# A change to a kernel

A Trainium2 kernel in Tile. Each change is traced through the code before it is run; then its result is given, and at the end why.

## The reference

~~~python
import jax, jax.numpy as jnp
from jax import lax
import numpy as np
D_MODEL = 1024
BATCH = 1
SEQ = 2048
DEPTH = 1
N_META = 16
ATT_HEADS = 16
HEAD_DIM = 64
ATT_WIDTH = ATT_HEADS * HEAD_DIM
POOL_WINDOWS = (2, 4, 8, 16)
POOL_GROUPS = len(POOL_WINDOWS)
POOL_WIDTH = D_MODEL
POOL_GROUP_WIDTH = POOL_WIDTH // POOL_GROUPS
MIX_WIDTH = ATT_WIDTH + POOL_WIDTH
Q_BLOCK = 128
LN_EPS = 1e-5
DEEPNORM_ALPHA = (2.0 * DEPTH) ** 0.25
DEEPNORM_BETA = (8.0 * DEPTH) ** -0.25
SPLITS = (ATT_WIDTH, 2 * ATT_WIDTH, 3 * ATT_WIDTH, 3 * ATT_WIDTH + ATT_HEADS,
          4 * ATT_WIDTH + ATT_HEADS, 4 * ATT_WIDTH + ATT_HEADS + POOL_WIDTH)
IN_COLS = 4 * ATT_WIDTH + ATT_HEADS + 2 * POOL_WIDTH
kernel_name = 'hybrid_fox_pool_deepnorm_layer'
def layer_norm(x, g, b):
    x32 = x.astype(jnp.float32)
    mu = jnp.mean(x32, axis=-1, keepdims=True)
    var = jnp.mean(jnp.square(x32 - mu), axis=-1, keepdims=True)
    y = (x32 - mu) * lax.rsqrt(var + LN_EPS) * g.astype(jnp.float32) + b.astype(jnp.float32)
    return y.astype(x.dtype)
def forgetting_attention(q, k, v, f_logit, b_forget):
    B, L, _ = q.shape
    q = q.reshape(B, L, ATT_HEADS, HEAD_DIM)
    k = k.reshape(B, L, ATT_HEADS, HEAD_DIM)
    v = v.reshape(B, L, ATT_HEADS, HEAD_DIM)
    log_f = jax.nn.log_sigmoid(f_logit.astype(jnp.float32) + b_forget.astype(jnp.float32))
    c = jnp.cumsum(log_f, axis=1)
    c_k = jnp.transpose(c, (0, 2, 1))
    key_pos = jnp.arange(L)
    scale = HEAD_DIM ** -0.5
    def attend(q_blk, c_blk, q_pos):
        s = jnp.einsum('bqhd,bkhd->bhqk', q_blk, k).astype(jnp.float32) * scale
        s = s + jnp.transpose(c_blk, (0, 2, 1))[..., :, None] - c_k[:, :, None, :]
        mask = key_pos[None, :] <= q_pos[:, None]
        s = jnp.where(mask[None, None], s, -jnp.inf)
        p = jax.nn.softmax(s, axis=-1).astype(v.dtype)
        return jnp.einsum('bhqk,bkhd->bqhd', p, v)
    o_meta = attend(q[:, :N_META], c[:, :N_META], jnp.arange(N_META))
    n_blk = (L - N_META) // Q_BLOCK
    q_blocks = jnp.moveaxis(q[:, N_META:].reshape(B, n_blk, Q_BLOCK, ATT_HEADS, HEAD_DIM), 1, 0)
    c_blocks = jnp.moveaxis(c[:, N_META:].reshape(B, n_blk, Q_BLOCK, ATT_HEADS), 1, 0)
    pos_blocks = (N_META + jnp.arange(n_blk * Q_BLOCK)).reshape(n_blk, Q_BLOCK)
    o_real = lax.map(lambda args: attend(*args), (q_blocks, c_blocks, pos_blocks))
    o_real = jnp.moveaxis(o_real, 0, 1).reshape(B, n_blk * Q_BLOCK, ATT_HEADS, HEAD_DIM)
    o = jnp.concatenate([o_meta, o_real], axis=1)
    return o.reshape(B, L, ATT_WIDTH)
def multiscale_pool(u, w_pool, pool_scale):
    B, L, _ = u.shape
    u32 = u.astype(jnp.float32)
    cs = jnp.pad(jnp.cumsum(u32, axis=1), ((0, 0), (1, 0), (0, 0)))
    t = jnp.arange(L)
    outs = []
    for gi, w in enumerate(POOL_WINDOWS):
        sl = slice(gi * POOL_GROUP_WIDTH, (gi + 1) * POOL_GROUP_WIDTH)
        csg = cs[:, :, sl]
        hi = csg[:, 1:]
        lo = jnp.pad(csg[:, :L + 1 - w], ((0, 0), (w - 1, 0), (0, 0)))
        cnt = jnp.minimum(t + 1, w).astype(jnp.float32)[None, :, None]
        outs.append((hi - lo) / cnt - u32[:, :, sl])
    d = jnp.stack(outs, axis=2)
    y = jnp.einsum('blgc,gce->blge', d, w_pool.astype(jnp.float32))
    y = y.reshape(B, L, POOL_WIDTH) * pool_scale.astype(jnp.float32)
    return y.astype(u.dtype)
def hybrid_layer(x, w_in, b_forget, w_pool, pool_scale, w_out, ln_g, ln_b):
    h = jnp.einsum('bld,dc->blc', x, w_in)
    q, k, v, f_logit, g_att, u, g_pool = jnp.split(h, SPLITS, axis=-1)
    a = forgetting_attention(q, k, v, f_logit, b_forget) * jax.nn.silu(g_att)
    p = multiscale_pool(u, w_pool, pool_scale) * jax.nn.silu(g_pool)
    y = jnp.einsum('blc,cd->bld', jnp.concatenate([a, p], axis=-1), w_out)
    return layer_norm(DEEPNORM_ALPHA * x + y, ln_g, ln_b)
def setup_inputs(seed: int = 0) -> dict:
    key = jax.random.key(seed)
    ks = jax.random.split(key, 13)
    f32 = jnp.float32
    x = jax.random.normal(ks[0], (BATCH, SEQ, D_MODEL), f32)
    meta_tokens = jax.random.normal(ks[1], (N_META, D_MODEL), f32)
    ln_in_g = 1.0 + 0.02 * jax.random.normal(ks[2], (D_MODEL,), f32)
    ln_in_b = 0.02 * jax.random.normal(ks[3], (D_MODEL,), f32)
    w_in = jax.random.normal(ks[4], (DEPTH, D_MODEL, IN_COLS), f32) * D_MODEL ** -0.5
    b_forget = (jnp.linspace(1.0, 6.0, ATT_HEADS, dtype=f32)[None, :]
                + 0.1 * jax.random.normal(ks[5], (DEPTH, ATT_HEADS), f32))
    w_pool = jax.random.normal(ks[6], (DEPTH, POOL_GROUPS, POOL_GROUP_WIDTH, POOL_GROUP_WIDTH), f32) * POOL_GROUP_WIDTH ** -0.5
    pool_scale = 1.0 + 0.1 * jax.random.normal(ks[7], (DEPTH, POOL_WIDTH), f32)
    w_out = jax.random.normal(ks[8], (DEPTH, MIX_WIDTH, D_MODEL), f32) * (MIX_WIDTH ** -0.5 * DEEPNORM_BETA)
    ln_g = 1.0 + 0.02 * jax.random.normal(ks[9], (DEPTH, D_MODEL), f32)
    ln_b = 0.02 * jax.random.normal(ks[10], (DEPTH, D_MODEL), f32)
    return {'x': x, 'meta_tokens': meta_tokens, 'ln_in_g': ln_in_g, 'ln_in_b': ln_in_b,
            'w_in': w_in, 'b_forget': b_forget, 'w_pool': w_pool, 'pool_scale': pool_scale,
            'w_out': w_out, 'ln_g': ln_g, 'ln_b': ln_b}
def reference(x, meta_tokens, ln_in_g, ln_in_b, w_in, b_forget, w_pool, pool_scale, w_out, ln_g, ln_b):
    B = x.shape[0]
    meta = jnp.broadcast_to(meta_tokens[None].astype(x.dtype), (B, N_META, D_MODEL))
    h = jnp.concatenate([meta, x], axis=1)
    h = layer_norm(h, ln_in_g, ln_in_b)
    for layer in range(DEPTH):
        h = hybrid_layer(h, w_in[layer], b_forget[layer], w_pool[layer], pool_scale[layer],
                         w_out[layer], ln_g[layer], ln_b[layer])
    return h[:, N_META:]
_drawn_inputs = setup_inputs
def setup_inputs(seed=0):
    import zlib
    import numpy as np
    out = dict(_drawn_inputs(seed))
    spreads = {}
    factors = {'meta_tokens': 8.0,
     'ln_in_g': 2.731,
     'ln_in_b': 2.931,
     'pool_scale': 3.182,
     'ln_g': 2.85,
     'ln_b': 2.921}
    for name, (base, spread) in spreads.items():
        noise = np.random.default_rng([zlib.crc32(name.encode()), seed]).standard_normal(out[name].shape)
        drawn = base * np.exp(spread * noise) if base else spread * noise
        out[name] = __import__('jax').numpy.asarray(drawn.astype(out[name].dtype))
    for name, factor in factors.items():
        out[name] = (out[name] * factor).astype(out[name].dtype)
    return out
~~~

## The kernel

This version passes the check below. Parts that the changes do not touch are left out, as marked.

~~~python
from collections import deque
from contextlib import ExitStack
import concourse.bass as bass
import concourse.tile as tile
from concourse import mybir
from concourse._compat import with_exitstack
from concourse.masks import make_identity
F32 = mybir.dt.float32
F32R = mybir.dt.float32r
BF16 = mybir.dt.bfloat16
AF = mybir.ActivationFunctionType
ALU = mybir.AluOpType
AX = mybir.AxisListType
P = 128
NM = 16
T = 2048
L = NM + T
D = 1024
KT = D // P
H = 16
DH = 64
NKT = 17
NEG = -1.0e30
EPS = 1e-5
ALPHA = 2.0 ** 0.25
WINDOWS = (2, 4, 8, 16)
CHUNKS = [(0, 416), (416, 828), (828, 1240), (1240, 1652), (1652, 2064)]
IN_ORDER = ("PE", "DVE", "Activation", "Pool")
DRAM = bass.MemoryType.DRAM
PSUM = bass.MemoryType.PSUM
def f32(ap):
    return ap.bitcast(F32)
@with_exitstack
# ... lines 34 to 53 left out
):
    nc = tc.nc
    last_on = {}
    def in_order(ins):
        raw = ins.ins
        e = str(raw.engine).split(".")[-1]
        if e in IN_ORDER:
            if e in last_on:
                tc.add_manual_dep(
                    raw, last_on[e].name,
                    mybir.DependencyInfo(mybir.DependencyClass.NoSync, mybir.DependencyReason.DATA),
                    reason="order",
                )
            last_on[e] = raw
        return ins
    class Ordered:
        def __init__(self, eng):
            self.eng = eng
        def __getattr__(self, name):
            f = getattr(self.eng, name)
            def call(*a, **k):
                return in_order(f(*a, **k))
            return call
# ... lines 77 to 84 left out
    mm = nc.tensor.matmul
    def dma(out, in_):
        out, in_ = out[tuple(slice(None) for _ in out.shape)], in_[tuple(slice(None) for _ in in_.shape)]
        nc.sync.dma_start(
            out.bitcast(F32) if out.dtype == F32R else out, in_.bitcast(F32) if in_.dtype == F32R else in_
        )
    def mm3(ps, ah, al, bh, bl, first, last):
        mm(ps, ah, bh, start=first, stop=False)
        mm(ps, ah, bl, start=False, stop=False)
        mm(ps, al, bh, start=False, stop=last)
    def split(hi, lo, src, lo_eng=None):
        nc.scalar.copy(out=hi, in_=src)
        (lo_eng or nc.vector).tensor_tensor(out=lo, in0=src, in1=f32(hi), op=ALU.subtract)
    dram = ctx.enter_context(tc.tile_pool(name="dram", bufs=1, space=DRAM))
    def dtile(name, shape, dt):
        return dram.tile(shape, dt, tag=name, name=name)
# ... lines 101 to 110 left out
        for half in "ap"
        for part in "hl"
    }
    hd = dtile("hd", [T, D], F32)
    yd = dtile("yd", [T, D], F32)
# ... lines 116 to 118 left out
    def pool(stack, name, **k):
        if k.get("space") is not DRAM:
            k["reuse_waits"] = "tile"
        return stack.enter_context(tc.tile_pool(name=name, bufs=1, **k))
    cpool = pool(ctx, "cpool", side="right")
    ident = cpool.tile([P, P], F32, tag="ident", name="ident")
    make_identity(mk_ident, ident)
    identb = cpool.tile([P, P], BF16, tag="identb", name="identb")
    nc.vector.tensor_copy(identb, ident)
    mask_q = cpool.tile([P, P], BF16, tag="mask_q", name="mask_q")
# ... lines 129 to 133 left out
    mask_k = cpool.tile([P, P], BF16, tag="mask_k", name="mask_k")
# ... lines 135 to 139 left out
    mask_c = cpool.tile([P, NM], BF16, tag="mask_c", name="mask_c")
# ... lines 141 to 149 left out
    eps_t = cpool.tile([P, 1], F32, tag="eps_t", name="eps_t")
    nc.vector.memset(eps_t, EPS)
    bf_t = cpool.tile([H, 1], F32, tag="bf_t", name="bf_t")
    dma(bf_t, b_forget)
    psc_t = cpool.tile([P, 8], F32, tag="psc_t", name="psc_t")
    dma(psc_t, pool_scale)
    def bcast_row(dst, src):
        dma(dst, src[None, :].broadcast_to([P, D]))
    wfr = cpool.tile([P, KT, 48], F32R, tag="wfr", name="wfr")
# ... lines 159 to 161 left out
    hh = htp.tile([P, KT, L], F32R, tag="hh", name="hh")
    hl = htp.tile([P, KT, L], F32R, tag="hl", name="hl")
    psd = pool(phase_a, "psd", space=PSUM, side="right")
    def dense():
        return psd.tile([P, 512], F32, tag="d", name="d", bufs=2)
# ... lines 167 to 169 left out
    with ExitStack() as vscope:
# ... lines 171 to 173 left out
        def wslot(kind):
            if kind == "wst":
                return vpool.tile([P, 512], F32, tag="wst", name="wst", bufs=3)
            return vpool.tile([P, 512], F32R, tag=kind, name=kind, bufs=KT + 1)
        def vslot():
            return vpool.tile([P, 8 * P], F32R, tag="vs", name="vs", bufs=2)
        g_bc = lnp.tile([P, D], F32, tag="g_bc", name="g_bc")
        b_bc = lnp.tile([P, D], F32, tag="b_bc", name="b_bc")
        xts = {}
        def ln_load(i):
            n = NM if i < 0 else P
            xt = lnp.tile([P, D], F32, tag="xt", name="xt", bufs=4)
            dma(xt[:n], meta if i < 0 else x[P * i : P * (i + 1), :])
            xts[i] = xt
        def ln_norm(i):
            n = NM if i < 0 else P
            xt = xts[i]
            st = lnp.tile([P, 2, 6], F32, tag="bst", name="bst", bufs=2)
            for k in range(2):
                nc.vector.bn_stats(out=st[:n, k, :], in_=xt[:n, 512 * k : 512 * (k + 1)])
            mv = lnp.tile([P, 2], F32, tag="mv", name="mv", bufs=2)
            nc.vector.bn_aggr(out=mv[:n], in_=st[:n])
            rs = lnp.tile([P, 1], F32, tag="rs", name="rs", bufs=2)
            nc.scalar.activation(out=rs[:n], in_=mv[:n, 1:2], func=AF.Sqrt, bias=eps_t[:n])
            nc.vector.reciprocal(rs[:n], rs[:n])
            nb = lnp.tile([P, 1], F32, tag="nb", name="nb", bufs=2)
# ... lines 200 to 209 left out
        def ln_turn(i):
            n = NM if i < 0 else P
            xt = xts.pop(i)
            c0 = 0 if i < 0 else NM + P * i
            for q in range(2):
                tp = pst.tile([P, 4, P], F32, tag="tr", name="tr", bufs=2)
                for k in range(4):
                    nc.tensor.transpose(
                        tp[:, k, :n], xt[:n, P * (4 * q + k) : P * (4 * q + k + 1)], ident[:n, :n]
                    )
                dst = (slice(None), slice(4 * q, 4 * q + 4), slice(c0, c0 + n))
                split(hh[dst], hl[dst], tp[:, :, :n])
        def wv_load(half, kt):
            st = wslot("wst")
            dma(st, wv[half, kt])
            return st
        def wv_split(st):
            h_, l_ = wslot("wvh"), wslot("wvl")
            split(h_, l_, st)
            return h_, l_
        def v_tile(half, wts, kt):
            n = min(P, L - P * kt)
            ps = dense()
# ... lines 233 to 242 left out
        def fuse_load(g, dh):
            us = []
            if dh == 0:
                us.append(wslot("wst"))
                dma(us[0].rearrange("p (k e) -> p k e", k=2), wpool[g])
            for k in range(2):
                us.append(wslot("wst"))
                dma(us[-1], wut[2 * g + k][:, 512 * dh : 512 * (dh + 1)])
            return us
        def fuse_split(us):
            r = []
            for u in us:
                h_, l_ = wslot("wvh"), wslot("wvl")
                split(h_, l_, u)
                r.append((h_, l_))
            return r
# ... lines 259 to 276 left out
        wfs = vpool.tile([P, KT, H], F32, tag="wfs", name="wfs")
# ... lines 278 to 301 left out
        sts = deque(wv_load(0, k) for k in range(3))
# ... lines 303 to 334 left out
    def w_load(src):
        st = wq.tile([P, KT, P], F32, tag="wst", name="wst")
        dma(st, src)
        return st
    def w_slots():
        return [wq.tile([P, KT, P], F32R, tag=t, name=t, bufs=2) for t in ("wh", "wl")]
    def w_split(st):
        wh, wl = w_slots()
        split(wh, wl, st, nc.gpsimd)
        return wh, wl
    fp = pool(qscope, "fp")
    tri = fp.tile([P, 16, 8], F32, tag="tri", name="tri")
# ... lines 347 to 355 left out
    ones = fp.tile([P, 1], F32, tag="ones", name="ones")
    nc.vector.memset(ones, 1.0)
    for c0, c1 in CHUNKS:
        n = c1 - c0
        ps = dense()
# ... lines 361 to 363 left out
        zc = fp.tile([H, 416], F32, tag="zc", name="zc")
# ... lines 365 to 369 left out
    FW = L // 8
    zf = fp.tile([P, FW], F32, tag="zf", name="zf")
    dma(zf, fd.rearrange("h (s t) -> (h s) t", s=8))
    af = fp.tile([P, FW], F32, tag="af", name="af")
    uf = fp.tile([P, FW], F32, tag="uf", name="uf")
    lf = fp.tile([P, FW], F32, tag="lf", name="lf")
    off = fp.tile([P, 1], F32, tag="off", name="off")
# ... lines 377 to 396 left out
    def forget_end():
        tp = pst.tile([P, 4, P], F32, tag="tr", name="tr", bufs=2)
        mm(tp[:, 0, 0:1], tri.rearrange("p a b -> p (a b)"), zf[:, FW - 1 : FW], start=True, stop=True)
        nc.vector.tensor_copy(off, tp[:, 0, 0:1])
        nc.vector.tensor_scalar(
            out=zf, in0=zf, scalar1=off, scalar2=-1.0, op0=ALU.add, op1=ALU.mult
        )
        ch = fp.tile([P, FW], F32R, tag="af", name="ch")
        cl = fp.tile([P, FW], F32R, tag="uf", name="cl")
        split(ch, cl, zf)
        for t, d in ((0, ch), (1, cl)):
            dma(cd[t].rearrange("h (s t) -> (h s) t", s=8), d)
    ka = qp.tile([66, L], F32R, tag="ka", name="ka")
    qa = qp.tile([66, L], F32R, tag="qa", name="qa")
# ... lines 411 to 413 left out
    def tick():
        sched["steps"] -= 1
        if not pend:
            sched["credit"] = 0.0
            return
        sched["credit"] += max(0.3, len(pend) / max(sched["steps"], 1) if sched["tail"] else 0.0)
        while pend and sched["credit"] >= 1.0:
            sched["credit"] -= 1.0
            pend.popleft()()
    later = []
    def proj(w, c0, c1):
        ps = dense()
        for k in range(KT):
            mm3(
                ps[:, : c1 - c0], w[0][:, k], w[1][:, k], hh[:, k, c0:c1], hl[:, k, c0:c1],
                k == 0, k == KT - 1,
            )
            tick()
        if later:
            later.pop()()
        return ps[:, : c1 - c0]
    def max_piece(mx, i, p):
        lo, hi = max(112, 1024 * p), min(1024 * (p + 1), P * i + 256)
        base = 1024 * p
        def go():
            ps = psm.tile([P, 1024], F32, tag="mx", name="mx", bufs=2)
# ... lines 440 to 450 left out
            nc.vector.tensor_reduce(
                out=mx[:, p, i : i + 1], in_=ps[:, lo - base : hi - base], axis=AX.X, op=ALU.max
            )
        return go
    def max_end(h, mx):
        def go():
            nc.vector.tensor_tensor(
                out=mx[:, 0, 7:16], in0=mx[:, 0, 7:16], in1=mx[:, 1, 7:16], op=ALU.max
            )
            nc.vector.tensor_tensor(
                out=mx[:, 0, 15:16], in0=mx[:, 0, 15:16], in1=mx[:, 2, 15:16], op=ALU.max
            )
        def go2():
            tp = pst.tile([P, 4, P], F32, tag="tr", name="tr", bufs=2)
            nc.tensor.transpose(tp[:NM, 0, :], mx[:, 0, :], ident)
            mh = qp.tile([NM, P], F32R, tag="mh", name="mh")
            ml = qp.tile([NM, P], F32R, tag="ml", name="ml")
            nc.scalar.activation(out=mh, in_=tp[:NM, 0, :], func=AF.Copy, scale=-1.0)
            nc.vector.scalar_tensor_tensor(
                out=ml, in0=tp[:NM, 0, :], scalar=-1.0, in1=f32(mh),
                op0=ALU.mult, op1=ALU.subtract,
            )
            dma(md[h][0], mh)
            dma(md[h][1], ml)
        return [nothing, go, nothing, nothing, go2]
    def qk_job(h, w, mid):
        mx = qp.tile([P, 3, NM], F32, tag="mxs", name="mxs", bufs=2)
        done = 0
        sched["tail"] = True
        sched["steps"] = KT
        for ci, (c0, c1) in enumerate(CHUNKS):
            ps = proj(w, c0, c1)
            if ci == 0:
                while pend:
                    pend.popleft()()
                sched["tail"] = False
                dma(ka[64:66, :], cd[:, h, :])
            lo = qp.tile([P, 416], F32R, tag="lo", name="lo", bufs=2)
            n = c1 - c0
            qd_, kd_ = qa[0:DH, c0:c1], ka[0:DH, c0:c1]
            nc.scalar.activation(out=qd_, in_=ps[0:DH, :], func=AF.Copy, scale=0.125)
            nc.scalar.copy(out=kd_, in_=ps[DH:P, :])
            nc.vector.scalar_tensor_tensor(
                out=lo[0:DH, :n], in0=ps[0:DH, :], scalar=0.125, in1=f32(qd_),
                op0=ALU.mult, op1=ALU.subtract,
            )
            nc.vector.tensor_tensor(
# ... lines 498 to 501 left out
            dma(qhd[h][:, c0:c1], qd_)
            while done < NM and P * done + 144 <= c1:
                for p in range((P * done + 255) // 1024 + 1):
                    pend.append(max_piece(mx, done, p))
                done += 1
            if ci == 1:
# ... lines 508 to 510 left out
    def gp_job(c, w, mid):
        for j in range(4):
            ps = proj(w, NM + 512 * j, NM + 512 * (j + 1))
            if j == 0:
                sg = qp.tile([P, T], F32, tag="sg", name="sg")
            nc.scalar.activation(out=sg[:, 512 * j : 512 * (j + 1)], in_=ps, func=AF.Silu)
            if j == 1:
                mid()
        sg_cur[0] = sg
    def ga_job(c, w, mid):
        for j in range(4):
            ps = proj(w, NM + 512 * j, NM + 512 * (j + 1))
            st = wq.tile([P, 512], F32, tag="gst", name="gst", bufs=2)
            nc.scalar.activation(out=st, in_=ps, func=AF.Silu)
            dma(gd[c][:, 512 * j : 512 * (j + 1)], st)
            if j == 1:
                mid()
    def u_job(c, w, mid):
# ... lines 529 to 531 left out
        for ci, (c0, c1) in enumerate(CHUNKS):
            n = c1 - c0
            ps = proj(w, c0, c1)
            u = qp.tile([P, NM + 416], F32, tag="u", name="u", bufs=2)
            nc.scalar.copy(out=u[:, NM : NM + n], in_=ps)
            first = NM
            if prev is not None:
                first = 0
                nc.scalar.copy(out=u[:, 0:NM], in_=prev[:, prev_n : prev_n + NM])
# ... lines 541 to 543 left out
            while k < win:
                first = first + k
                tag = "s" if 2 * k < win else "sl"
                nx = qp.tile([P, NM + 416], F32, tag=tag, name="s", bufs=2)
                nc.gpsimd.tensor_tensor(
                    out=nx[:, first : NM + n], in0=s[:, first : NM + n],
                    in1=s[:, first - k : NM + n - k], op=ALU.add,
                )
                s = nx
                k *= 2
            o0 = 2 * NM if c0 == 0 else NM
            t0 = c0 + o0 - NM - NM
            m = NM + n - o0
            def finish(s=s, u=u, n=n, o0=o0, t0=t0, m=m):
                nc.vector.scalar_tensor_tensor(
                    out=s[:, o0 : NM + n], in0=s[:, o0 : NM + n], scalar=1.0 / win,
                    in1=u[:, o0 : NM + n], op0=ALU.mult, op1=ALU.subtract,
                )
                nc.vector.scalar_tensor_tensor(
                    out=s[:, o0 : NM + n], in0=s[:, o0 : NM + n], scalar=psc_t[:, c : c + 1],
                    in1=sg[:, t0 : t0 + m], op0=ALU.mult, op1=ALU.mult,
                )
                ph = qp.tile([P, 416], F32R, tag="ph", name="ph", bufs=2)
                pl = qp.tile([P, 416], F32R, tag="pl", name="pl", bufs=2)
                split(ph[:, :m], pl[:, :m], s[:, o0 : NM + n], nc.gpsimd)
                dma(xmix["p", "h"][c, :, t0 : t0 + m], ph[:, :m])
                dma(xmix["p", "l"][c, :, t0 : t0 + m], pl[:, :m])
            later.append(finish)
            if ci == 1:
                mid()
    others = []
    for c in range(8):
        others.append((gp_job, c, wgp[c]))
        others.append((u_job, c, None))
    for c in range(8):
        others.append((ga_job, c, wga[c]))
    jobs = [others.pop(0), others.pop(0)]
    for h in range(H):
        jobs.append((qk_job, h, wqk[h]))
        while len(others) > 3 and 24 - len(others) < 2 + (h + 1) * 19 // 15:
            jobs.append(others.pop(0))
    jobs += others
    last_qk = max(n for n, j in enumerate(jobs) if j[0] is qk_job)
    sched["tail"] = False
    def fetch(n):
        if n < len(jobs) and jobs[n][2] is not None:
            return w_load(jobs[n][2])
        return None
    def ready(n, st):
        if st is not None:
            return w_split(st)
        w = w_slots()
        for t in range(2):
            dma(w[t], wupd[jobs[n][1]][t])
        return w
    cur = ready(0, fetch(0))
    state = {"st": fetch(1)}
    def nothing():
        pass
    pend.extend([nothing] * 3 + [forget_chain] + [nothing] * 5 + [forget_end])
    def run_jobs(n0, n1):
        for n in range(n0, n1):
            fn, a, _ = jobs[n]
            def mid():
                if n + 1 < len(jobs):
                    state["w"] = ready(n + 1, state["st"])
                    state["st"] = fetch(n + 2)
            w = state.get("w") or cur
            if fn is not qk_job:
                m = n
                steps = 0
                while m < len(jobs) and jobs[m][0] is not qk_job:
                    steps += 40 if jobs[m][0] is u_job else 32
                    m += 1
                sched["steps"] = steps + KT
                sched["tail"] = True
            fn(a, w, mid)
    run_jobs(0, last_qk + 2)
    while pend:
        pend.popleft()()
    qscope.close()
# ... lines 625 to 630 left out
    def kv_set(pl, s):
        ka = pl.tile([68, L], F32R, tag=f"ka{s}", name="ka")
        kb = pl.tile([P, L], F32R, tag=f"kb{s}", name="kb")
        vt = pl.tile([P, NKT - 1, P + 2], F32R, tag=f"vt{s}", name="vt")
        vc = pl.tile([P, 4, P + 2], F32R, tag=f"vc{s}", name="vc")
        nc.gpsimd.memset(f32(ka[0:2, :]), 1.0)
        nc.gpsimd.memset(f32(vc[96:P]), 0.0)
        for v in (vt, vc):
            nc.gpsimd.memset(f32(v[:, :, P : P + 2]), 1.0)
        kas.append(ka)
        kbs.append(kb)
        vts.append((vt, vc))
    kv_set(kvs[0], 0)
    zo = kvs[0].tile([P, DH + 2], F32R, tag="zo", name="zo")
    nc.vector.memset(f32(zo[:, 0:DH]), 0.0)
    nc.vector.memset(f32(zo[:, DH:]), 1.0)
    NQ = 3
    qas = []
    for s in range(NQ):
        qa = kvs[0].tile([68, 512], F32R, tag=f"qa{s}", name="qa")
        nc.vector.memset(f32(qa[0:4, :]), 1.0)
        qas.append(qa)
    loaded = {h: 0 for h in range(H)}
    def load_kv(h, j):
        ka, kb, (vt, vc) = kas[h % 2], kbs[h % 2], vts[h % 2]
        half, h8 = divmod(h, 8)
        while loaded[h] <= j:
            i = loaded[h]
            loaded[h] += 1
            c0, c1 = 512 * i + (NM if i else 0), 512 * (i + 1) + NM
            dma(ka[2:4, c0:c1], cd[:, h, c0:c1])
            dma(ka[4:68, c0:c1], khd[h][:, c0:c1])
            dma(kb[0:DH, c0:c1], khd[h][:, c0:c1])
            dma(kb[DH:P, c0:c1], lod[h][DH:P, c0:c1])
            dma(vt[:, 4 * i : 4 * i + 4, 0:P], vd[half][h8, :, 4 * i : 4 * i + 4, :])
            dma(vc[P - NM : P, i, 0:P], vd[half][h8, :NM, 4 * i + 4, :])
    seqn = [(h, j) for h in range(H - 2) for j in range(4)]
    seqn += [(h, j) for j in range(3, -1, -1) for h in (H - 2, H - 1)]
    NB = len(seqn)
    qt = {}
    def load_q(n):
        h, j = seqn[n]
        qa = qas[n % NQ]
        qb = kvs[0].tile([P, 512], F32R, tag="qb", name="qb", bufs=NQ)
        sl = slice(NM + 512 * j, NM + 512 * (j + 1))
        dma(qa[0:2, :], md[h][:, 4 * j : 4 * j + 4, :].rearrange("a t q -> a (t q)"))
        dma(qa[4:68, :], qhd[h][:, sl])
        dma(qb[0:DH, :], lod[h][0:DH, sl])
        dma(qb[DH:P, :], qhd[h][:, sl])
        qt[n] = (qa, qb)
    last_use = {h: max(n for n, t in enumerate(seqn) if t[0] == h) for h in range(H)}
    fetched = [0]
    def prefetch(n):
        while fetched[0] < min(NB, n + 3):
            h, j = seqn[fetched[0]]
            if h >= 2 and last_use[h - 2] >= n:
                return
            load_kv(h, j)
            load_q(fetched[0])
            fetched[0] += 1
    load_kv(0, 0)
    load_q(0)
    fetched[0] = 1
    run_jobs(last_qk + 2, len(jobs))
    phase_a.close()
    phase_w = ExitStack()
    bw = pool(phase_w, "bw", side="right")
    psd1 = pool(phase_b, "psd1", space=PSUM)
    pso = pool(phase_b, "pso", space=PSUM)
    bp = pool(phase_b, "bp")
    kv_set(bp, 1)
    wsl = {}
    def wo_load(pl, half, n, k):
        st = pl.tile([P, 512], F32, tag="wst", name="wst", bufs=2)
        dma(st, wout[8 * half + k, :, 512 * n : 512 * (n + 1)])
        return st
    def wo_split(pl, half, n, k, st, eng=None):
        wh = pl.tile([P, 512], F32R, tag="wh", name="wh", bufs=KT)
        wl = pl.tile([P, 512], F32R, tag="wl", name="wl", bufs=KT)
        split(wh, wl, st, eng)
        wsl[half, n, k] = (wh, wl)
    def load_x(pl, half, tt, bufs=2):
        xs = []
        for part in "hl":
            t = pl.tile([P, 8, P], F32R, tag="x" + part, name="x" + part, bufs=bufs)
            dma(t, xmix[half, part][:, :, P * tt : P * (tt + 1)].rearrange("c p t -> p c t"))
            xs.append(t)
        return xs
    def wo_task(args):
        def a():
            st = wo_load(bw, *args)
            todo_late.append((state["round"] + 2, lambda: wo_split(bw, *args, st, nc.gpsimd)))
        return a
    def wo_tasks(half, n):
        return [wo_task((half, n, k)) for k in range(KT)]
    wtasks = deque(wo_tasks(1, 0))
    todo_late = deque()
    def pool_proj():
        for n in range(2):
            while (1, n, KT - 1) not in wsl:
                yield 0
            nxt = load_x(bw, "p", 0)
            for tt in range(16):
                xs = nxt
                if tt < 15:
                    nxt = load_x(bw, "p", tt + 1)
                ht = bw.tile([P, 512], F32, tag="ht", name="ht", bufs=2)
                sl = (slice(P * tt, P * (tt + 1)), slice(512 * n, 512 * (n + 1)))
                dma(ht, hd[sl])
                ps = psd1.tile([P, 512], F32, tag="d", name="d", bufs=1)
                for k in range(KT):
                    wh, wl = wsl[1, n, k]
                    for i, (a, b) in enumerate(((0, wh), (0, wl), (1, wh))):
                        last = k == KT - 1 and i == 2
                        mm(ps, xs[a][:, k], b, start=k == 0 and i == 0, stop=last)
                        if not last:
                            yield 1
                yt = bw.tile([P, 512], F32, tag="yt", name="yt", bufs=2)
                nc.vector.scalar_tensor_tensor(
                    out=yt, in0=ht, scalar=ALPHA, in1=ps, op0=ALU.mult, op1=ALU.add
                )
                dma(yd[sl], yt)
                yield 2
            wtasks.extend(wo_tasks(1, 1) if n == 0 else wo_tasks(0, 0))
    filler = pool_proj()
    filled = [0]
    def fill(n, force=False):
        while n > 0:
            r = next(filler, None)
            if not r:
                return
            filled[0] += 1
            n -= 1
            if r == 2 and not force:
                return
    def units(j):
        full = [(kt, 0, 512) for kt in range(4 * j)]
        us = [full[a : a + 2] for a in range(0, 4 * j, 2)]
        us.append([(4 * j, 0, 512), (4 * j + 1, 112, 400)])
        us.append([(4 * j + 2, 240, 272), (4 * j + 3, 368, 144), (4 * j + 4, 496, 16)])
        return us
    araw = {}
    post = []
    def after(d, fn):
        state["id"] = state.get("id", 0) + 1
        post.append((state["round"] + d, state["id"], fn))
    def chunk_end(p, j):
        sl = slice(512 * j, 512 * (j + 1))
        st = bp.tile([P, 8], F32, tag="st", name="st", bufs=2)
        dma(st, sd[p][:, sl].rearrange("a (b c) -> a b c", c=8))
        def s1():
            nc.vector.reciprocal(st, st)
            dma(rd[p][:, sl].rearrange("a (b c) -> a b c", c=8), st)
            rb = bp.tile([P, 512], F32, tag="rb", name="rb", bufs=2)
            for e in range(2):
                dma(rb[DH * e : DH * (e + 1), :], rd[p][e : e + 1, sl].broadcast_to([DH, 512]))
            sg = bp.tile([P, 512], F32, tag="sg", name="sg", bufs=2)
            dma(sg, gd[p][:, sl])
            def s2():
                a = araw.pop((p, j))
                for t in (rb, sg):
                    nc.gpsimd.tensor_tensor(out=a, in0=a, in1=t, op=ALU.mult)
                def s3():
                    ah = bp.tile([P, 512], F32R, tag="ah", name="ah", bufs=2)
                    al = bp.tile([P, 512], F32R, tag="al", name="al", bufs=2)
                    nc.vector.tensor_copy(out=ah, in_=a)
                    nc.gpsimd.tensor_tensor(out=al, in0=a, in1=f32(ah), op=ALU.subtract)
                    dma(xmix["a", "h"][p, :, sl], ah)
                    dma(xmix["a", "l"][p, :, sl], al)
                after(3, s3)
            after(2, s2)
        after(2, s1)
    seq = []
    for n, (h, j) in enumerate(seqn):
        us = units(j)
        for i, u in enumerate(us):
            seq.append((n, i, u, len(us)))
    units_state = {}
    units_tu = {}
    accs = {}
    def emit_s(m):
        n, i, u, nu = seq[m]
        h, j = seqn[n]
        qa, qb = qt[n]
        ka, kb = kas[h % 2], kbs[h % 2]
        ps = pss.tile([P, 1024], F32, tag="s", name="s", bufs=2)
        off = 0
        places = []
        for kt, q0, w in u:
            o = ps[:, off : off + w]
            ks = slice(P * kt, P * (kt + 1))
            if w == NM:
                ks = slice(P * kt - P + NM, P * kt + NM)
            diag = kt >= 4 * j
            places.append((kt, q0, w, off))
            off += w
            mm(o, ka[:, ks], qa[:, q0:512], start=True, stop=False)
            mm(o, kb[:, ks], qb[:, q0:512], start=False, stop=not diag)
            if diag:
                m0 = 16 if kt == 4 * j else 0
                mw = min(P, m0 + w) - m0
                mask = mask_c if w == NM else mask_k[:, m0 : m0 + mw]
                mm(o[:, 0:mw], identb, mask, start=False, stop=True)
        ph = bp.tile([P, 1024], F32R, tag="ph", name="ph", bufs=2)
        pl = bp.tile([P, 1024], F32R, tag="pl", name="pl", bufs=2)
        nc.scalar.activation(out=ph[:, :off], in_=ps[:, :off], func=AF.Exp)
        nc.scalar.activation(out=ps[:, :off], in_=ps[:, :off], func=AF.Exp)
        units_state[m] = (ph, pl, places)
        late_pl[m] = (ps, ph, pl, off)
        if i < 2 * j:
            if i == 0:
                accs[n] = bp.tile([P, 512], F32, tag="acc", name="acc", bufs=2)
                tu = accs[n]
            else:
                tu = bp.tile([P, 512], F32, tag="tu", name="tu", bufs=3)
            nc.gpsimd.tensor_tensor(
                out=tu, in0=f32(ph[:, 0:512]), in1=f32(ph[:, 512:1024]), op=ALU.add
            )
            units_tu[m] = tu
    def emit_pl(m):
        n, i, u, nu = seq[m]
        h, j = seqn[n]
        if 3 <= i <= 2 * j + 1:
            nc.vector.tensor_tensor(out=accs[n], in0=accs[n], in1=units_tu.pop(m - 2), op=ALU.add)
            if i == 2 * j + 1:
                th = bp.tile([P, 512], F32R, tag="th", name="th")
                tl = bp.tile([P, 512], F32R, tag="tl", name="tl")
                nc.vector.tensor_copy(out=th, in_=accs[n])
                nc.vector.tensor_tensor(out=tl, in0=accs[n], in1=f32(th), op=ALU.subtract)
                accs[n] = (th, tl)
        ps, ph, pl, off = late_pl.pop(m)
        nc.vector.tensor_tensor(
            out=pl[:, :off], in0=ps[:, :off], in1=f32(ph[:, :off]), op=ALU.subtract
        )
    late_pl = {}
    xy = {}
    def emit_pv(m):
        n, i, u, nu = seq[m]
        h, j = seqn[n]
        vt, vc = vts[h % 2]
        ph, pl, places = units_state.pop(m)
        if i == 0:
            xy[0] = pso.tile([P, 512], F32, tag="x", name="xo", bufs=2)
            xy[1] = pso.tile([P, 512], F32, tag="y", name="yo", bufs=1)
        xo, yo = xy[0], xy[1]
        last_u = i == nu - 1
        np_ = len(places)
        full = i < 2 * j
        for idx, (kt, q0, w, off) in enumerate(places):
            first = i == 0 and idx == 0
            sl = slice(off, off + w)
            rows, v = (slice(96, P), vc[:, j]) if w == NM else (slice(0, P), vt[:, kt])
            mm(
                xo[:, q0:512], v[rows, 0:P], ph[rows, sl],
                start=first, stop=last_u and idx == np_ - 1,
            )
            if not full:
                mm(yo[0 : DH + 2, q0:512], zo[rows], ph[rows, sl], start=first, stop=False)
        if last_u and j:
            for t in accs.pop(n):
                mm(yo[0 : DH + 2, :], zo, t, start=False, stop=False)
        for idx, (kt, q0, w, off) in enumerate(places):
            rows, v = (slice(96, P), vc[:, j]) if w == NM else (slice(0, P), vt[:, kt])
            mm(
                yo[0 : DH + 2, q0:512], v[rows, DH:], pl[rows, off : off + w],
                start=full and i == 0 and idx == 0, stop=last_u and idx == np_ - 1,
            )
        if last_u:
            c1 = bp.tile([65, 512], F32, tag="c1", name="c1", bufs=2)
            nc.scalar.copy(out=c1, in_=yo[0:65, :])
            t = bp.tile([DH, 512], F32, tag="t", name="t", bufs=2)
            nc.vector.tensor_tensor(out=t, in0=xo[DH:P, :], in1=c1[0:DH, :], op=ALU.add)
            p, e = divmod(h, 2)
            if e == 0:
                araw[p, j] = bp.tile([P, 512], F32, tag="araw", name="araw", bufs=5)
            sl = slice(512 * j, 512 * (j + 1))
            nc.vector.tensor_tensor(
                out=araw[p, j][DH * e : DH * (e + 1), :], in0=xo[0:DH, :], in1=t, op=ALU.add
            )
            dma(sd[p][e : e + 1, sl], c1[64:65, :])
            if e == 1:
                after(1, lambda: chunk_end(p, j))
    total_fill = 2 * 16 * KT * 3
    nseq = len(seq)
    def service():
        state["round"] += 1
        r = state["round"]
        while todo_late and todo_late[0][0] <= r:
            todo_late.popleft()[1]()
        if wtasks:
            wtasks.popleft()()
        due = sorted(t for t in post if t[0] <= r)
        for t in due:
            post.remove(t)
            t[2]()
    state["round"] = 0
    state["fill"] = 0.0
    def weight(m):
        n, i, u, nu = seq[m] if m < nseq else seq[-1]
        return 2.0 if i < nu - 2 else 1.0
    LEAD, TAIL = 20, 12
    for m in range(nseq + 1):
        if m < nseq:
            emit_s(m)
        if m >= LEAD:
            w = [weight(t) for t in range(m, max(nseq - TAIL, m + 1))]
            state["fill"] += (total_fill - filled[0]) * w[0] / sum(w)
            k = min(int(state["fill"]), 6)
            state["fill"] = min(state["fill"] - k, 4.0)
            fill(k)
        if m < nseq:
            emit_pl(m)
        if m > 0:
            emit_pv(m - 1)
        if m < nseq and seq[m][1] == 0:
            prefetch(seq[m][0])
        service()
    fill(total_fill, True)
    while post or wtasks or todo_late:
        service()
    phase_b.close()
    phase_c = ExitStack()
    psc = pool(phase_c, "psc", space=PSUM)
    cp = pool(phase_c, "cp")
    g_bc = cp.tile([P, D], F32, tag="g_bc", name="g_bc")
    b_bc = cp.tile([P, D], F32, tag="b_bc", name="b_bc")
    bcast_row(g_bc, ln_g)
    bcast_row(b_bc, ln_b)
    order = [4 * j + i for j in range(3, -1, -1) for i in range(4)]
    def c_load(tt):
        xs = load_x(cp, "a", tt, 4)
        yt = cp.tile([P, D], F32, tag="yt", name="yt", bufs=6)
        dma(yt, yd[P * tt : P * (tt + 1), :])
        st = cp.tile([P, 2, 6], F32, tag="bst", name="bst", bufs=6)
        return xs, yt, st
    def c_half(xs, yt, st, n):
        ps = psc.tile([P, 512], F32, tag="d", name="d", bufs=4)
        nsl = slice(512 * n, 512 * (n + 1))
        for k in range(KT):
            wh, wl = wsl[0, n, k]
            mm3(ps, xs[0][:, k], xs[1][:, k], wh, wl, k == 0, k == KT - 1)
        nc.vector.tensor_tensor(out=yt[:, nsl], in0=ps, in1=yt[:, nsl], op=ALU.add)
        nc.vector.bn_stats(out=st[:, n, :], in_=yt[:, nsl])
    AHEAD = 2
    sts = [wo_load(cp, 0, 1, k) for k in range(2)]
    tiles = [c_load(order[i]) for i in range(3)]
    for k in range(KT):
        wo_split(cp, 0, 1, k, sts[k])
        if k + 2 < KT:
            sts.append(wo_load(cp, 0, 1, k + 2))
    for i in range(AHEAD):
        c_half(*tiles[i], 0)
    for i, tt in enumerate(order):
        if i + AHEAD < 16:
            c_half(*tiles[i + AHEAD], 0)
        if i + 3 < 16:
            tiles.append(c_load(order[i + 3]))
        xs, yt, st = tiles[i]
        c_half(xs, yt, st, 1)
        mv = cp.tile([P, 2], F32, tag="mv", name="mv", bufs=2)
        nc.vector.bn_aggr(out=mv, in_=st)
        rs = cp.tile([P, 1], F32, tag="rs", name="rs", bufs=2)
        nc.scalar.activation(out=rs, in_=mv[:, 1:2], func=AF.Sqrt, bias=eps_t)
        nc.vector.reciprocal(rs, rs)
        nc.vector.tensor_scalar(
            out=yt, in0=yt, scalar1=mv[:, 0:1], scalar2=rs, op0=ALU.subtract, op1=ALU.mult
        )
        last = i >= 14
        for q in range(2 if last else 1):
            qs = slice(512 * q, 512 * (q + 1)) if last else slice(0, D)
            eng = nc.vector if last else nc.gpsimd
            eng.tensor_tensor(out=yt[:, qs], in0=yt[:, qs], in1=g_bc[:, qs], op=ALU.mult)
            eng.tensor_tensor(out=yt[:, qs], in0=yt[:, qs], in1=b_bc[:, qs], op=ALU.add)
            dma(out[P * tt : P * (tt + 1), qs], yt[:, qs])
    phase_c.close()
    phase_w.close()
# ... lines 1007 to 1010 left out
    def cols(lo, n):
        return w[:, lo : lo + n]
    def col_tiles(m):
        return m.reshape(KT, P, 8, P).transpose(2, 1, 0, 3)
# ... lines 1015 to 1037 left out
def kernel(**inputs):
    import concourse.bacc as _bacc
    import concourse.tile as _tile
    from concourse import mybir as _mybir
    from concourse.bass_utils import run_bass_kernel_spmd as _run
    nc = _bacc.Bacc("TRN2", target_bir_lowering=False, num_devices=1)
    arrays, args = {}, []
    for name, arr in _layout(inputs).items():
        arrays[f"in_{name}_dram"] = arr
        args.append(
            nc.dram_tensor(
                f"in_{name}_dram", arr.shape, _mybir.dt.from_np(arr.dtype), kind="ExternalInput"
            ).ap()
        )
    args.append(nc.dram_tensor("out_0_dram", (T, D), F32, kind="ExternalOutput").ap())
# ... lines 1053 to 1057 left out
~~~

## The check

Each version is built for the chip and then run in the instruction-level simulator with its race detector on. The run must end, and the outputs must be finite and agree with the reference within bounds. A version can fail by a data race, a semaphore race, a deadlock, NaN or inf, wrong values, a read of memory that it has not written, or a refusal by the build. The simulator fills memory that was never written with NaN and refuses most reads of bytes that still belong to an earlier tile. Tile gives a tile its slot at its first write; tiles of one tag take their slots in the order in which the code first writes them, while other ready work may be reordered; a deadlock over slots is found when the kernel is built.

## Change 1, to the kernel above

~~~diff
--- before.py
+++ after.py
@@ -680,10 +680,10 @@
         qt[n] = (qa, qb)
     last_use = {h: max(n for n, t in enumerate(seqn) if t[0] == h) for h in range(H)}
     fetched = [0]
-    def prefetch(n):
+    def prefetch(n, nv):
         while fetched[0] < min(NB, n + 3):
             h, j = seqn[fetched[0]]
-            if h >= 2 and last_use[h - 2] >= n:
+            if h >= 2 and last_use[h - 2] >= nv:
                 return
             load_kv(h, j)
             load_q(fetched[0])
@@ -701,7 +701,7 @@
     kv_set(bp, 1)
     wsl = {}
     def wo_load(pl, half, n, k):
-        st = pl.tile([P, 512], F32, tag="wst", name="wst", bufs=2)
+        st = pl.tile([P, 512], F32, tag="wst", name="wst", bufs=4)
         dma(st, wout[8 * half + k, :, 512 * n : 512 * (n + 1)])
         return st
     def wo_split(pl, half, n, k, st, eng=None):
@@ -725,34 +725,40 @@
         return [wo_task((half, n, k)) for k in range(KT)]
     wtasks = deque(wo_tasks(1, 0))
     todo_late = deque()
-    def pool_proj():
+    def out_tiles(half, n, tiles, base, scale):
+        while (half, n, KT - 1) not in wsl:
+            yield 0
+        nxt = load_x(bw, "ap"[half], tiles[0])
+        for i, tt in enumerate(tiles):
+            xs = nxt
+            if i + 1 < len(tiles):
+                nxt = load_x(bw, "ap"[half], tiles[i + 1])
+            ht = bw.tile([P, 512], F32, tag="ht", name="ht", bufs=2)
+            sl = (slice(P * tt, P * (tt + 1)), slice(512 * n, 512 * (n + 1)))
+            dma(ht, base[sl])
+            ps = psd1.tile([P, 512], F32, tag="d", name="d", bufs=1)
+            for k in range(KT):
+                wh, wl = wsl[half, n, k]
+                for t, (a, b) in enumerate(((0, wh), (0, wl), (1, wh))):
+                    last = k == KT - 1 and t == 2
+                    mm(ps, xs[a][:, k], b, start=k == 0 and t == 0, stop=last)
+                    if not last:
+                        yield 1
+            yt = bw.tile([P, 512], F32, tag="yt", name="yt", bufs=2)
+            nc.vector.scalar_tensor_tensor(
+                out=yt, in0=ht, scalar=scale, in1=ps, op0=ALU.mult, op1=ALU.add
+            )
+            dma(yd[sl], yt)
+            yield 2
+    EARLY = [12, 13, 14, 15]
+    def out_proj():
         for n in range(2):
-            while (1, n, KT - 1) not in wsl:
-                yield 0
-            nxt = load_x(bw, "p", 0)
-            for tt in range(16):
-                xs = nxt
-                if tt < 15:
-                    nxt = load_x(bw, "p", tt + 1)
-                ht = bw.tile([P, 512], F32, tag="ht", name="ht", bufs=2)
-                sl = (slice(P * tt, P * (tt + 1)), slice(512 * n, 512 * (n + 1)))
-                dma(ht, hd[sl])
-                ps = psd1.tile([P, 512], F32, tag="d", name="d", bufs=1)
-                for k in range(KT):
-                    wh, wl = wsl[1, n, k]
-                    for i, (a, b) in enumerate(((0, wh), (0, wl), (1, wh))):
-                        last = k == KT - 1 and i == 2
-                        mm(ps, xs[a][:, k], b, start=k == 0 and i == 0, stop=last)
-                        if not last:
-                            yield 1
-                yt = bw.tile([P, 512], F32, tag="yt", name="yt", bufs=2)
-                nc.vector.scalar_tensor_tensor(
-                    out=yt, in0=ht, scalar=ALPHA, in1=ps, op0=ALU.mult, op1=ALU.add
-                )
-                dma(yd[sl], yt)
-                yield 2
+            yield from out_tiles(1, n, range(16), hd, ALPHA)
             wtasks.extend(wo_tasks(1, 1) if n == 0 else wo_tasks(0, 0))
-    filler = pool_proj()
+        while (KT - 1, 3) not in gated:
+            yield 0
+        yield from out_tiles(0, 0, EARLY, yd, 1.0)
+    filler = out_proj()
     filled = [0]
     def fill(n, force=False):
         while n > 0:
@@ -770,6 +776,7 @@
         us.append([(4 * j + 2, 240, 272), (4 * j + 3, 368, 144), (4 * j + 4, 496, 16)])
         return us
     araw = {}
+    gated = set()
     post = []
     def after(d, fn):
         state["id"] = state.get("id", 0) + 1
@@ -797,9 +804,10 @@
                     nc.gpsimd.tensor_tensor(out=al, in0=a, in1=f32(ah), op=ALU.subtract)
                     dma(xmix["a", "h"][p, :, sl], ah)
                     dma(xmix["a", "l"][p, :, sl], al)
-                after(3, s3)
-            after(2, s2)
-        after(2, s1)
+                    gated.add((p, j))
+                after(2, s3)
+            after(4, s2)
+        after(4, s1)
     seq = []
     for n, (h, j) in enumerate(seqn):
         us = units(j)
@@ -831,8 +839,8 @@
                 mw = min(P, m0 + w) - m0
                 mask = mask_c if w == NM else mask_k[:, m0 : m0 + mw]
                 mm(o[:, 0:mw], identb, mask, start=False, stop=True)
-        ph = bp.tile([P, 1024], F32R, tag="ph", name="ph", bufs=2)
-        pl = bp.tile([P, 1024], F32R, tag="pl", name="pl", bufs=2)
+        ph = bp.tile([P, 1024], F32R, tag="ph", name="ph", bufs=3)
+        pl = bp.tile([P, 1024], F32R, tag="pl", name="pl", bufs=3)
         nc.scalar.activation(out=ph[:, :off], in_=ps[:, :off], func=AF.Exp)
         nc.scalar.activation(out=ps[:, :off], in_=ps[:, :off], func=AF.Exp)
         units_state[m] = (ph, pl, places)
@@ -902,7 +910,7 @@
             nc.vector.tensor_tensor(out=t, in0=xo[DH:P, :], in1=c1[0:DH, :], op=ALU.add)
             p, e = divmod(h, 2)
             if e == 0:
-                araw[p, j] = bp.tile([P, 512], F32, tag="araw", name="araw", bufs=5)
+                araw[p, j] = bp.tile([P, 512], F32, tag="araw", name="araw", bufs=6)
             sl = slice(512 * j, 512 * (j + 1))
             nc.vector.tensor_tensor(
                 out=araw[p, j][DH * e : DH * (e + 1), :], in0=xo[0:DH, :], in1=t, op=ALU.add
@@ -928,24 +936,27 @@
     def weight(m):
         n, i, u, nu = seq[m] if m < nseq else seq[-1]
         return 2.0 if i < nu - 2 else 1.0
-    LEAD, TAIL = 20, 12
-    for m in range(nseq + 1):
+    LEAD, TAIL = 12, 24
+    for m in range(nseq + 2):
         if m < nseq:
             emit_s(m)
         if m >= LEAD:
-            w = [weight(t) for t in range(m, max(nseq - TAIL, m + 1))]
-            state["fill"] += (total_fill - filled[0]) * w[0] / sum(w)
-            k = min(int(state["fill"]), 6)
+            if m < nseq - TAIL:
+                w = [weight(t) for t in range(m, nseq - TAIL)]
+                state["fill"] += (total_fill - filled[0]) * w[0] / sum(w)
+            else:
+                state["fill"] = 8.0
+            k = min(int(state["fill"]), 8)
             state["fill"] = min(state["fill"] - k, 4.0)
             fill(k)
         if m < nseq:
             emit_pl(m)
-        if m > 0:
-            emit_pv(m - 1)
-        if m < nseq and seq[m][1] == 0:
-            prefetch(seq[m][0])
+        if m > 1:
+            emit_pv(m - 2)
+        if 0 < m < nseq:
+            prefetch(seq[m][0], seq[m - 1][0])
         service()
-    fill(total_fill, True)
+    fill(2 * total_fill, True)
     while post or wtasks or todo_late:
         service()
     phase_b.close()
@@ -956,37 +967,40 @@
     b_bc = cp.tile([P, D], F32, tag="b_bc", name="b_bc")
     bcast_row(g_bc, ln_g)
     bcast_row(b_bc, ln_b)
-    order = [4 * j + i for j in range(3, -1, -1) for i in range(4)]
+    order = [4 * j + i for j in range(2, -1, -1) for i in range(4)] + EARLY
     def c_load(tt):
-        xs = load_x(cp, "a", tt, 4)
-        yt = cp.tile([P, D], F32, tag="yt", name="yt", bufs=6)
+        xs = load_x(cp, "a", tt, 6)
+        yt = cp.tile([P, D], F32, tag="yt", name="yt", bufs=8)
         dma(yt, yd[P * tt : P * (tt + 1), :])
-        st = cp.tile([P, 2, 6], F32, tag="bst", name="bst", bufs=6)
+        st = cp.tile([P, 2, 6], F32, tag="bst", name="bst", bufs=8)
         return xs, yt, st
-    def c_half(xs, yt, st, n):
-        ps = psc.tile([P, 512], F32, tag="d", name="d", bufs=4)
+    def c_half(tt, xs, yt, st, n):
         nsl = slice(512 * n, 512 * (n + 1))
-        for k in range(KT):
-            wh, wl = wsl[0, n, k]
-            mm3(ps, xs[0][:, k], xs[1][:, k], wh, wl, k == 0, k == KT - 1)
-        nc.vector.tensor_tensor(out=yt[:, nsl], in0=ps, in1=yt[:, nsl], op=ALU.add)
+        if n or tt not in EARLY:
+            ps = psc.tile([P, 512], F32, tag="d", name="d", bufs=4)
+            for k in range(KT):
+                wh, wl = wsl[0, n, k]
+                mm3(ps, xs[0][:, k], xs[1][:, k], wh, wl, k == 0, k == KT - 1)
+            nc.vector.tensor_tensor(out=yt[:, nsl], in0=ps, in1=yt[:, nsl], op=ALU.add)
         nc.vector.bn_stats(out=st[:, n, :], in_=yt[:, nsl])
-    AHEAD = 2
-    sts = [wo_load(cp, 0, 1, k) for k in range(2)]
-    tiles = [c_load(order[i]) for i in range(3)]
+    AHEAD = 3
+    WAHEAD = 4
+    tiles = [c_load(order[i]) for i in range(2)]
+    sts = [wo_load(cp, 0, 1, k) for k in range(WAHEAD)]
+    tiles += [c_load(order[i]) for i in range(2, AHEAD + 1)]
     for k in range(KT):
         wo_split(cp, 0, 1, k, sts[k])
-        if k + 2 < KT:
-            sts.append(wo_load(cp, 0, 1, k + 2))
+        if k + WAHEAD < KT:
+            sts.append(wo_load(cp, 0, 1, k + WAHEAD))
     for i in range(AHEAD):
-        c_half(*tiles[i], 0)
+        c_half(order[i], *tiles[i], 0)
     for i, tt in enumerate(order):
         if i + AHEAD < 16:
-            c_half(*tiles[i + AHEAD], 0)
-        if i + 3 < 16:
-            tiles.append(c_load(order[i + 3]))
+            c_half(order[i + AHEAD], *tiles[i + AHEAD], 0)
+        if i + AHEAD + 1 < 16:
+            tiles.append(c_load(order[i + AHEAD + 1]))
         xs, yt, st = tiles[i]
-        c_half(xs, yt, st, 1)
+        c_half(tt, xs, yt, st, 1)
         mv = cp.tile([P, 2], F32, tag="mv", name="mv", bufs=2)
         nc.vector.bn_aggr(out=mv, in_=st)
         rs = cp.tile([P, 1], F32, tag="rs", name="rs", bufs=2)
~~~

### Trace

1. The diff, hunk by hunk.
   - `prefetch(n, nv)`: the K/V overwrite guard uses `nv`.
   - `wo_load`: tag `wst` goes from 2 to 4 slots, in `bw` and `cp`.
   - `out_tiles`/`out_proj` replace `pool_proj` and add an attention-half pass over tiles 12..15, columns 0:512, which reads and rewrites `yd`.
   - `gated` is new; the `chunk_end` delays become 4, 4, 2.
   - `ph`/`pl` go to 3 slots, `araw` to 6.
   - Main loop: `LEAD, TAIL = 12, 24`, one more trip, `emit_pv(m - 2)`, prefetch on every trip with `0 < m < nseq`, forced fill doubled.
   - Tail: new `order`, 6 `xh`/`xl`, 8 `yt`/`bst`, and `c_half` skips half 0 of EARLY tiles.

2. Sequence numbers. `units(j)` gives 2, 4, 6, 8 units, so 20 per head and nseq = 320. Heads 0..13 fill 0..279. Then (14,3) is 280..287, (15,3) 288..295, (14,2) 296..301, (15,2) 302..307, (14,1) 308..311, (15,1) 312..315, (14,0) 316..317, (15,0) 318..319. The loop runs m = 0..321, and m = 321 emits pv(319). Every unit gets its pv.

3. `ph`/`pl` with three slots: is one overwritten before its pv? `emit_s(m)` takes the slot of m-3, whose pv was issued in trip m-1. Live sets are m-2, m-1, m, exactly three. `ps` (2 slots) is last read by `emit_pl(m)` in its own trip, so the longer pv lag does not touch it.

4. `th`/`tl` have one slot each. They are written in `emit_pl` of the last unit and read in its pv two trips later. The next write is at least four trips on, because j=0 chunks write none and j=1 chunks have 4 units (311, then 315). The read precedes the next write in code order.

5. K/V overwrite. Head h reuses the buffers of h-2. In trip m, pv has been issued through m-2. The guard lets the load through only when `last_use[h - 2] < seq[m - 1][0]`, so the old head's last unit is at most m-2. That is exact. Does the load come in time? Head 15 needs chunk 55 finished: nv = 56 first at m = 281, and `emit_s` of chunk 57 is at m = 288. Prefetch now runs every trip, so m = 281 catches it.

6. First trips. m = 0 no longer prefetches. Units 0 and 1 both belong to chunk 0, loaded beforehand. At m = 1 prefetch loads chunks 1 and 2; `emit_s(2)` needs chunk 1. Chunk n+2 overwrites `qas[(n-1) % 3]` and the `qb` of n-1, whose `emit_s` calls are all issued by then. The Q slots hold.

7. Delays in `chunk_end`: could `rb`, `sg` or `st` demand a third slot before the first is read? With last unit E, `chunk_end` runs in trip E+2, s1 at E+6, s2 at E+10, s3 at E+12. Within a pair the odd head's E are 21, 25, 31, 39. `rb` is written at 27, 31, 37, 45 and read at 31, 35, 41, 49; the third write at 37 follows the first read at 31. For the last pair, E = 295, 307, 315, 319 gives s1 at 301, 313, 321, 325 and s2 at 305, 317, 325, 329; no third live buffer. `st` is written in trip E+2 and last used at E+6, the same spacing of four trips.

8. `araw`, 6 slots. Pair p+1 first writes at 43, 47, 53, 61 relative to 40p; pair p is finished at 33, 37, 43, 51. The write at 53 takes the slot of (p,0), done at 33; the write at 61 takes (p,1), done at 37. The writes at 43 and 47 take slots of pair p-1. In the last pair (7,3) takes (5,2)'s slot. No later reader is waited on.

9. Filler: can the generator be stuck on `yield 0` at the final fill, dropping EARLY work? Pool work is 2·16·24 = 768 steps. The pacing divides what remains over trips up to 295, and from 296 each trip asks for 8, so the pool part ends about 296..299. The next call extends `wtasks` with (0,0): 8 loads, one per trip, each split two rounds later, so `wsl[0,0,7]` exists by about 305..308. `gated.add((7, 3))` happens at trip 295+12 = 307. EARLY then needs 4·24 = 96 steps; 308..321 offers 14·8 = 112, and a 24-step tile fits three calls exactly. The forced fill takes any remainder, since neither gate can still be closed by then.

10. Data of the EARLY pass. `EARLY` tokens are 1536..2047, which is j = 3; pairs 0..6 had s3 issued by trip 40·6+51 = 291 at the latest. `gated.add` follows both `xmix` stores in code, so `load_x(bw, "a", ...)` is a later DRAM read that Tile orders. `dma(ht, base[sl])` reads `yd` after the pool pass stored it, and the store back passes through `ht` and `yt`. Scale 1.0 adds the attention half once; `c_half` runs its matmuls and add only `if n or tt not in EARLY` and still runs `bn_stats`. Nothing is added twice.

11. Slots in `bw`: (0,0) splits overwrite (1,1) weights only after the last pool matmul was issued, because the extension follows the loop. `xh`/`xl`, `ht`, `yt` rotate in two with readers issued first. The single `psd1` bank is evacuated before `yield 2`. `range(16)` and the list both index and have lengths.

12. Space in the attention phase, in bytes.
   - `bw`: wst 8192, wh 16384, wl 16384, xh 8192, xl 8192, ht 4096, yt 4096 = 65536.
   - `bp`: K/V set 26912; ph 12288, pl 12288, acc 4096, tu 6144, th+tl 4096, c1+t 8192, araw 12288, rb+sg+ah+al 16384, st 64 = 102752.
   - `kvs[0]`: 26912 + zo 288 + qa 6144 + qb 6144 = 39488.
   - `cpool` printed: 512+256+256+256+32+32+32+32+1536 = 2944.

   The total is 210720 against about 208 KiB, which the Trainium skill derives from 224 less 16 of descriptor scratch. That leaves about 2,100 bytes. Some mask and pool lines are left out, so small scratch there cannot be excluded; the printed tiles fit.

13. Tail space: `cp` about 131.8 KB with `bw` and `cpool` gives about 200 KB; it fits. PSUM stays at 4+3+1 banks, matching the 8 banks in the Trainium skill.

14. Tail indices. `tiles` starts with 4; trip i uses index i+3 and loads i+4. The load takes the x slot of i-2 and the `yt` slot of i-4, both finished. `order` has 12+4 = 16 distinct tiles. `sts[k + 4]` reuses slot k after its split. `wsl[0, 1]` is complete before any n = 1 half. Half-0 stats for EARLY read `yt` loaded after the rewritten `yd`.

15. Weighing. Legality: the new operands are existing kinds on the same engines. The riskiest access is the lagged pv against reloaded K/V, closed by `last_use[h - 2] >= nv`; the next is the `yd` rewrite, closed by the `gated` test and DRAM tracking. The remaining doubt is the SBUF margin of about 2,100 bytes. The forecast is that the version passes.

Verdict before the run: it passes the check (chance of passing: 85 in 100).

### Result

The version passed the check.

## Why change 1 passed

A near version gave wrong values:

~~~text
output 0 (1, 2048, 1024): relative error 3.149e-02 (under 2e-2 is asked for); farthest at (0, 1987, 328): 1.5525442361831665 for -0.3927600383758545
~~~

From that version to this one:

~~~diff
--- before.py
+++ after.py
@@ -681,8 +681,8 @@
     last_use = {h: max(n for n, t in enumerate(seqn) if t[0] == h) for h in range(H)}
     fetched = [0]
-    def prefetch(n):
+    def prefetch(n, nv):
         while fetched[0] < min(NB, n + 3):
             h, j = seqn[fetched[0]]
-            if h >= 2 and last_use[h - 2] >= n:
+            if h >= 2 and last_use[h - 2] >= nv:
                 return
             load_kv(h, j)
@@ -954,6 +954,6 @@
         if m > 1:
             emit_pv(m - 2)
-        if m < nseq and seq[m][1] == 0:
-            prefetch(seq[m][0])
+        if 0 < m < nseq:
+            prefetch(seq[m][0], seq[m - 1][0])
         service()
     fill(2 * total_fill, True)
~~~

The easiest place to break is the V buffer of head 13. With `emit_pv(m - 2)`, trip 280, the first unit of (14,3), has issued pv only through unit 278. Unit 279, the last of (13,3), is still to come.

In the near version `prefetch(seq[m][0])` runs there with n = 56. `last_use[13]` is 55, so `last_use[h - 2] >= n` no longer blocks. `load_kv(15, 3)` then rewrites `kas[1]`, `kbs[1]` and `vts[1]` ahead of pv(279) in code order. Tile keeps the code order of conflicting accesses, so pv(279) reads head 15's V: finite and wrong, with no race.

Unit 279 covers `4 * j + 2`, `4 * j + 3` and the 16-key corner, hence queries 240..511 of j = 3, rows 1776..2047. The message's farthest row, 1987, lies among them. The message names no head, but the code leaves only 13: the bound `n + 3` holds every earlier head's load back until three chunks after the old head's last.

The passing version tests `nv = seq[m - 1][0]`. It reaches 56 first at m = 281, after pv(279) is issued. Calling `prefetch` on every trip makes that load happen, before `emit_s(288)` needs it. The deciding rule, that Tile honours the order the code writes for conflicting accesses to the same tile, comes from the language of the kernel.

The trace in hindsight. Step 5 decided it: it names the `nv` guard, the exact m-2 bound and the trip 281 load, which is where the near version differs. Recounted: units 0..319, the E values 21, 25, 31, 39, 768 pool steps, 96 EARLY steps against 112, and 210720 bytes against about 208 KiB all hold. Steps 12 and 13 rested partly on left-out pool and mask lines; the pass settles the doubt over the margin of about 2,100 bytes and the gates of step 9 for the simulator. A chip run was not made.

To carry over. When a consumer is delayed by one more loop trip, recheck every guard that frees its input buffers against the last consumer issued, not the current unit; a late-written read takes the new data silently. Check too that the stricter guard is retried before the data is needed.
